# A change to a kernel

A Trainium2 kernel in Tile. Each change is traced through the code before it is run; then its result is given, and at the end why.

## The inputs

From the reference program:

~~~python
D_MODEL = 1024
BATCH = 1
SEQ = 128
DEPTH = 2
DEC_BATCH = 1
DEC_SEQ = 512
PAST_LEN = 128
GRID_W = 64
ROPE_BASE = 10000.0
EPS = 1e-6
Q_BLOCK = 128
H_A = 4
DK_A = 64
DV_A = 128
GATE_RANK = 16
GATE_TAU = 16.0
CHUNK = 64
W_A = H_A * DV_A
H_B = 8
Q_RANK = 384
KV_RANK = 256
NOPE_B = 64
ROPE_B = 32
V_B = 64
QK_B = NOPE_B + ROPE_B
W_B = H_B * V_B
H_C = 4
D_C = 64
W_C = H_C * 2 * D_C
D_FF = 4 * D_MODEL
N_BRANCH = 3
IN_WIDTHS = (H_A * DK_A, H_A * DK_A, W_A, W_A, 2 * GATE_RANK, Q_RANK, KV_RANK, ROPE_B, H_C * 2 * D_C, H_C * 2 * D_C, W_C, N_BRANCH * D_MODEL)
IN_COLS = sum(IN_WIDTHS)
kernel_name = 'hybrid_gla_mla_diff_prefix_dit_step'
~~~

The reference program's inputs, by name, type and shape:

~~~text
x_prompt: float32 [1, 128, 1024]
x_sample: float32 [1, 512, 1024]
state_gla: float32 [1, 2, 2, 4, 64, 128]
cache_mla_ckv: float32 [1, 2, 128, 256]
cache_mla_krope: float32 [1, 2, 128, 32]
cache_diff_k: float32 [1, 2, 128, 4, 2, 64]
cache_diff_v: float32 [1, 2, 128, 4, 128]
c: float32 [1, 1024]
c_ctx: float32 [1024]
w_mod: float32 [2, 1024, 6144]
b_mod: float32 [2, 6144]
g_norm1: float32 [2, 1024]
g_norm2: float32 [2, 1024]
w_in: float32 [2, 1024, 6848]
w_gla_a2: float32 [2, 2, 16, 256]
b_gla_a: float32 [2, 2, 256]
g_gla_out: float32 [2, 128]
g_mla_qa: float32 [2, 384]
g_mla_kva: float32 [2, 256]
w_mla_uq: float32 [2, 384, 768]
w_mla_uk: float32 [2, 256, 512]
w_mla_uv: float32 [2, 256, 512]
g_mla_q: float32 [2, 96]
g_mla_k: float32 [2, 96]
g_diff_q: float32 [2, 64]
g_diff_k: float32 [2, 64]
lam_qk: float32 [2, 4, 64]
g_diff_sub: float32 [2, 128]
w_o_gla: float32 [2, 512, 1024]
w_o_mla: float32 [2, 512, 1024]
w_o_diff: float32 [2, 512, 1024]
w_out: float32 [2, 1024, 1024]
w_mlp1: float32 [2, 1024, 4096]
w_mlp2: float32 [2, 4096, 1024]
~~~

## The kernel

This version passes the check below. Parts that the changes do not touch are left out, as marked.

~~~python
import math
from contextlib import ExitStack, contextmanager
import numpy as np
import concourse.bacc as bacc
import concourse.bass as bass
import concourse.tile as tile
from concourse import mybir
from concourse.bass_utils import run_bass_kernel_spmd
F32 = mybir.dt.float32
F32R = mybir.dt.float32r
I32 = mybir.dt.int32
U8 = mybir.dt.uint8
# ... lines 13 to 18 left out
DEPTH = 2
NL = 512
NP = 128
T = NL + NP
EPS = 1e-6
GRID_W = 64
HALVES = ((0, 256), (256, 640))
# ... lines 26 to 32 stand in the diff
    "rowb": ("tab", 1), "tabmq": ("tab", 1), "tabmk": ("tab", 1), "lampr": ("tab", 1),
    "krn": ("tab", 1), "aan": ("tab", 1), "krg": ("tab", 1), "krc": ("tab", 1), "sskr": ("tab", 1),
# ... lines 35 to 39 left out
    "gla_q": ("gla", 1), "gla_k": ("gla", 1), "gla_es": ("gla", 1), "gla_p": ("gla", 10), "gla_v": ("gla", 5),
# ... lines 41 to 47 stand in the diff
    "tabdq": ("dif", 1), "tabdk": ("dif", 1), "df_q": ("dif", 5), "df_k": ("dfr", 5), "df_v": ("dif", 10),
    "df_sq": ("dif", 1), "df_q0": ("dif", 2), "df_q1": ("dif", 2), "df_k0": ("dif", 2), "df_k1": ("dif", 2), "df_kl": ("dif", 2),
# ... lines 50 to 56 stand in the diff
class Net:
    def __init__(self, nc, tc, a):
        self.nc, self.tc, self.a = nc, tc, a
    def S(self, shape, dt, name):
        pool, bufs = TAGS[name] if name in TAGS else ("small", 2)
        return self.pools[pool].tile(list(shape), dt, name=name, tag=name, bufs=bufs)
    def P(self, shape, name):
        if name not in PSB[self.psn]:
            name = "g"
        return self.ps.tile(list(shape), F32, name=name, tag=name, bufs=PSB[self.psn][name])
    def load_w(self, src, shape):
        nc = self.nc
        c = "wx"[self.turn % 2] if "w2" in self.open else "w"
        self.turn += 1
        raw = self.S(shape, F32, c + "raw")
        nc.sync.dma_start(raw, src)
# ... lines 73 to 79 stand in the diff
        mm = self.nc.tensor.matmul
        mm(out, wh, xh, start=first, stop=False)
        mm(out, wh, xl, start=False, stop=False)
        mm(out, wl, xh, start=False, stop=last)
    def gemm(self, out, ws, hs, c0, c1):
        n = len(hs)
        for k in range(n):
            (wh, wl), (xh, xl) = ws[k], hs[k]
            self.mm3(out, wh, wl, xh[:, c0:c1], xl[:, c0:c1], k == 0, k == n - 1)
# ... lines 89 to 100 left out
        for _ in range(3):
# ... lines 102 to 107 left out
        nc.vector.tensor_tensor(lo, src, hi.bitcast(F32), op=ALU.subtract)
    def fill(self, n):
        while n > 0 and self.fillq:
            if next(self.fillq[0], self) is self:
                self.fillq.pop(0)
            else:
                n -= 1
    @staticmethod
    def drain(g):
        for _ in g:
            pass
# ... lines 119 to 143 left out
    def cond(self):
# ... lines 145 to 147 left out
        th = self.S([128, 16], F32, "cth")
        nc.scalar.activation(th, self.csil, AF.Tanh, scale=0.5)
        nc.vector.scalar_tensor_tensor(self.csil, th, 1.0, self.csil, op0=ALU.add, op1=ALU.mult)
        nc.vector.tensor_scalar(self.csil, self.csil, 0.5, None, op0=ALU.mult)
    def cond_rows(self):
        nc = self.nc
        cb = self.S([128, 2, 1024], F32, "condb")
        for s in range(2):
            for q in range(2):
                p = self.P([128, 512], "g")
                for j in range(4):
                    c = self.csil[:, s * 8 + q * 4 + j:][:, 0:1]
                    nc.tensor.matmul(p[:, j * 128:j * 128 + 128], c.to_broadcast([128, 128]), self.ident)
                nc.scalar.copy(cb[:, s, q * 512:q * 512 + 512], p)
        self.condb = cb
    def mod_tile(self, l, i, buf="modw"):
        nc = self.nc
        w = self.S([128, 1024], F32, buf)
        nc.sync.dma_start(w, self.a["wmod"][l, i])
        for s in range(2):
            junk = self.S([128, 1024], mybir.dt.bfloat16, "mjunk")
            nc.vector.tensor_tensor_reduce(
                out=junk, in0=w, in1=self.condb[:, s], scale=1.0, scalar=0.0,
                op0=ALU.mult, op1=ALU.add, accum_out=self.modv[l][:, i, s:s + 1])
        if i % 4 == 3:
            self.mod_fin(l, i - 3, 4)
    def mod_first(self, b, kind):
        nc = self.nc
        p = self.P([128, 512], "g")
        for j in range(2):
            w = self.S([128, 4, 512], F32, "mraw")
            nc.sync.dma_start(w, self.a["wmods"][kind, b, j])
            for k in range(4):
                nc.tensor.matmul(p[0:2], self.csil[:, j * 4 + k::8], w[:, k], start=(j + k == 0), stop=(j + k == 4))
        row = self.S([2, 512], F32, "mrow")
        nc.scalar.copy(row, p[0:2])
        p = self.P([128, 4, 2], "g")
        for i in range(4):
            nc.tensor.transpose(p[:, i], row[:, i * 128:i * 128 + 128], self.ident[0:2, 0:2])
        i0 = kind * 8 + b * 4
        nc.vector.tensor_copy(self.modv[0][:, i0:i0 + 4], p)
        self.mod_fin(0, i0, 4)
    def mod_fin(self, l, i0, n):
        nc = self.nc
        kind = i0 // 8
# ... lines 193 to 196 left out
        if kind in (1, 4):
# ... lines 198 to 203 left out
    def mod_some(self, n):
        for _ in range(n):
            if self.pending:
                self.mod_tile(*self.pending.pop(0))
    def stat_begin(self):
        self.sq = self.S([128, T], F32, "sqacc")
# ... lines 210 to 226 left out
    def norm_scale(self, half):
# ... lines 228 to 231 left out
        st = bc[:, 384:384 + nt]
# ... lines 233 to 271 left out
    def rope_tables(self, which):
        nc = self.nc
        for nm, g0, n, o in which:
            cs = self.S([128, 4, 2, n], F32, f"tab{nm}")
# ... lines 276 to 286 left out
    def rotate(self, out, x, tab, tt, grp, n, eng):
        cs = self.tab[tab]
        q = n // 4
        t1 = self.S([128, grp, n], F32, f"rt1_{n}")
        t2 = self.S([128, grp, n], F32, f"rt2_{n}")
        eng.tensor_tensor(t1, x, cs[:, tt, 0].unsqueeze(1).to_broadcast([128, grp, n]), op=ALU.mult)
        for b in range(2):
            for hf in range(2):
                i0 = hf * 2 * q + (1 - b) * q
                o0 = hf * 2 * q + b * q
                eng.tensor_tensor(
                    t2[:, :, o0:o0 + q], x[:, :, i0:i0 + q],
                    cs[:, tt, 1, o0:o0 + q].unsqueeze(1).to_broadcast([128, grp, q]), op=ALU.mult)
        eng.tensor_tensor(out, t1, t2, op=ALU.add)
# ... lines 301 to 307 left out
        for tt in range(5):
# ... lines 309 to 315 left out
    def proj_nat(self, l, idx, h, outs, tag=("g", "f")):
        nc = self.nc
        w = [self.load_w(self.a["wn"][l, idx, j], [128, 4, 256]) for j in range(2)]
        ws = [(w[k // 4][0][:, k % 4], w[k // 4][1][:, k % 4]) for k in range(8)]
        for tt in range(5):
            p = self.P([128, 512], tag[tt % len(tag)])
            self.gemm_nat(p[:, :256], ws, h, tt * 128)
            nc.scalar.copy(outs[tt], p[:, :256])
            yield
    def gla_gates(self, l):
# ... lines 326 to 330 left out
        for tt in range(5):
            pt = self.P([128, 512], "gt")
# ... lines 333 to 338 left out
            nc.vector.scalar_tensor_tensor(e[:, tt], m[tt], 2.0, z, op0=ALU.mult, op1=ALU.subtract)
            nc.scalar.activation(e[:, tt], e[:, tt], AF.Exp)
        nc.scalar.activation(e, e, AF.Ln, bias=1.0)
        for tt in range(5):
            nc.vector.tensor_tensor(m[tt], m[tt], e[:, tt], op=ALU.subtract)
        self.g = m
    def gla_qk(self, l, h):
# ... lines 346 to 348 left out
        for hd in range(4):
# ... lines 350 to 356 stand in the diff
                    nc.scalar.mul(self.qd[r:r + 64, hd, c0:c1], p[0:64, :n], 0.125)
                    nc.vector.tensor_copy(self.kd[r:r + 64, hd, c0:c1], p[64:128, :n])
    def gla_r(self, l, h, js):
        nc = self.nc
        for j in js:
            w = self.load_w(self.a["wfm"][l, 4 + j], [128, 8, 128])
# ... lines 363 to 387 left out
    def gla_state(self, l):
        nc = self.nc
        st = self.S([128, 4, 4, 128], F32, "gla_es")
        st = [st[:, c] for c in range(4)]
# ... lines 392 to 416 left out
        for i in range(3):
            for r, c, n in ((0, i, i + 1), (64, 3 - i, 2 - i)):
                for hd in range(4):
                    nc.vector.scalar_tensor_tensor(
                        st[n][r:r + 64, hd], st[c][r:r + 64, hd], et[r:r + 64, c, hd:hd + 1],
                        ds[c][r:r + 64, hd], op0=ALU.mult, op1=ALU.add)
        self.st = st
    def gla_chunk(self, l, c):
        nc = self.nc
        cs = slice(c * 128, c * 128 + 128)
        pi, pf = self.PI[c], self.PF[c]
        q, k = self.qd[:, :, cs], self.kd[:, :, cs]
# ... lines 429 to 431 left out
        for li, h in enumerate(LEVELS + (1,)):
            n = 64 // h
# ... lines 434 to 442 stand in the diff
            k5, q5 = lv(kt, h), lv(qt, h)
            ki, qi = lv(k, h), lv(q, h)
            for r, u in ((0, 1), (64, 0)):
                rs = slice(r, r + 64)
                nc.vector.tensor_tensor(q5[rs, :, :, u], qi[rs, :, :, u], d5[rs, :, :, u], op=ALU.mult)
                if h == 1:
                    nc.scalar.mul(q5[rs, :, :, 1 - u], qi[rs, :, :, 1 - u], 2.0)
                    nc.gpsimd.memset(k5[rs, :, :, u], 0.0)
                    nc.vector.tensor_copy(k5[rs, :, :, 1 - u], ki[rs, :, :, 1 - u])
            if h > 1:
                nc.vector.tensor_tensor(kt, k, dt, op=ALU.mult)
            p = self.P([128, 4, 128], "go")
# ... lines 455 to 468 left out
        for hd in range(4):
# ... lines 470 to 472 left out
        sq = self.S([128, 4, 128], F32, "gla_o")
# ... lines 474 to 481 left out
        for hd in range(4):
            nc.tensor.transpose(p[:, hd], on[:, hd], self.ident)
        y = self.S([128, 4, 128], F32, "ya")
        nc.sync.dma_start(y, self.yr[:, :, cs])
        nc.vector.scalar_tensor_tensor(y, p, self.ghalf, y, op0=ALU.mult, op1=ALU.mult)
        nc.sync.dma_start(self.yd[0][:, :, cs], y)
    def gla_chunks(self, l):
        self.qz = {}
        for h in LEVELS:
# ... lines 491 to 494 left out
            nc.gpsimd.memset(zv[64:128, :, :, 1], 0.0)
# ... lines 496 to 502 stand in the diff
        gens = [self.proj_tail(l, h), self.proj_nat(l, 2, h, self.kvn),
                self.proj_nat(l, 3, h, [q[:, 0:256] for q in self.qdn])]
        for g in gens:
            for _ in range(2):
                next(g)
        for g in gens:
            self.drain(g)
    def mla_latent(self, l):
        nc = self.nc
        ss = self.S([128, 3, 5], F32, "mla_ss")
        for tt in range(5):
# ... lines 514 to 522 left out
        for tt in range(5):
# ... lines 524 to 528 left out
        for i in range(5):
# ... lines 530 to 533 left out
            hi = self.S([128, n], F32R, "latq" if isq else "latk")
# ... lines 535 to 538 left out
            pv = p.rearrange("p a b -> p (a b)")
# ... lines 540 to 553 left out
            else:
                self.ckvT.append((hi, lo))
# ... lines 556 to 560 left out
        nc.scalar.activation(j[:, :32], krc, AF.Square, accum_out=self.sskr[:, 4:5])
        gk = self.row[:, 160:192]
        for tt in range(4):
            self.rotate(self.krg[:, tt:tt + 1], self.krn[:, tt:tt + 1], "mk", tt, 1, 32, nc.gpsimd)
        nc.gpsimd.tensor_tensor(self.krg[:, 4], krc, gk, op=ALU.mult)
        nc.gpsimd.tensor_tensor(self.krg[:, 5], self.krn[:, 4], gk, op=ALU.mult)
    def mla_keys(self, l, grp):
# ... lines 568 to 575 stand in the diff
        rk = self.S([128, 6, 4], F32, "mla_rk")
        rq = self.S([128, 5, 4], F32, "mla_rq")
        self.up[grp] = (qn, kn, rq)
        for kt in range(6):
            p = self.P([128, 512], "g")
            self.gemm_nat(p[:, 0:256], wks, self.ckvT, kt * 128)
# ... lines 582 to 591 stand in the diff
            yield
        self.rsqrt(rk.rearrange("p a b -> p (a b)"), ssk.rearrange("p a b -> p (a b)"), 1.0 / 96, 24)
        for kt in range(6):
# ... lines 595 to 597 left out
                rk[:, kt].unsqueeze(2).to_broadcast([128, 4, 64]), op=ALU.mult)
# ... lines 599 to 617 stand in the diff
                    self.row[:, 128:160].unsqueeze(1).to_broadcast([128, 4, 32]), op=ALU.mult)
            qn.append(q)
            yield
        self.rsqrt(rq.rearrange("p a b -> p (a b)"), ssq.rearrange("p a b -> p (a b)"), 1.0 / 96, 20)
        nc.vector.tensor_scalar(rq, rq, 96.0 ** -0.5, None, op0=ALU.mult)
    def mla_values(self, l, grp):
        nc = self.nc
        w = self.load_w(self.a["wuv"][l, grp], [128, 2, 256])
# ... lines 626 to 636 left out
    def softmax(self, sc, rq, out, tag):
        nc = self.nc
        nm = self.S([128, 1], F32, f"sm_m")
        ax = AX.XY if len(sc.shape) == 3 else AX.X
        nc.vector.tensor_reduce(out=nm, in_=sc, axis=ax, op=ALU.max, negate=True)
        b = self.S([128, 1], F32, f"sm_b")
        nc.vector.tensor_tensor(b, nm, rq, op=ALU.mult)
        s = self.S([128, 1], F32, f"sm_s{tag}")
        nc.scalar.activation(out, sc, AF.Exp, bias=b, scale=rq, accum_out=s)
        return s
    def mla_stack(self, grp, hd):
        nc, gqk = self.nc, self.gqk
        qn, kn, rq = self.up[grp]
        p = self.P([128, 512], "t")
        for tt in range(4):
            nc.tensor.transpose(p[0:96, tt * 128:tt * 128 + 128], qn[tt][:, hd], self.ident)
        qh = self.S([96, T], F32R, "mla_qh")
        ql = self.S([96, T], F32R, "mla_ql")
# ... lines 655 to 658 left out
        for tt in range(4):
            nc.tensor.transpose(p[0:96, tt * 128:tt * 128 + 128], kn[tt][:, hd], self.ident)
        kh = self.S([96, T + 128], F32R, "mla_kh")
        kl = self.S([96, T + 128], F32R, "mla_kl")
# ... lines 663 to 672 left out
        return qh, ql, kh, kl
    def mla_scores(self, grp, hd, qp, stk):
        nc = self.nc
        qh, ql, kh, kl = stk
        rq = self.up[grp][2]
        pts = []
        for qt in (2 * qp, 2 * qp + 1):
            cs = slice(qt * 128, qt * 128 + 128)
            sc = self.P([128, 2, 512], "sc")
            for j in range(2):
                ks = slice(j * 320, j * 320 + 320)
                self.mm3(sc[:, j, 0:320], qh[:, cs], ql[:, cs], kh[:, ks], kl[:, ks], True, True)
            pt = self.S([128, T], F32, "pt")
# ... lines 686 to 698 stand in the diff
            pts.append(pt)
        return pts
    def mla_values_dot(self, hd, qp, pts, pv):
        nc = self.nc
        e, pr = hd % 2, hd // 2
        o = pv[:, qp * 256:qp * 256 + 256]
        for k0 in (0, 2, 4):
# ... lines 706 to 712 left out
            th = self.S([128, 512], F32R, "mla_th")
            tl = self.S([128, 512], F32R, "mla_tl")
            n = nk * 256
            nc.scalar.copy(th[:, :n], p[:, :n])
            nc.vector.tensor_tensor(tl[:, :n], p[:, :n], th[:, :n].bitcast(F32), op=ALU.subtract)
            for i in range(nk):
                kt = k0 + i
                vw = self.vv[kt][:, pr, 2 * e:2 * e + 2].rearrange("p a b -> p (a b)")
                nc.tensor.matmul(o, vw, th[:, i * 256:i * 256 + 256], start=(kt == 0), stop=False)
                nc.tensor.matmul(o, vw, tl[:, i * 256:i * 256 + 256], start=False, stop=(kt == 4))
    def mla_prompt(self, grp, hd, stk, pp):
# ... lines 724 to 731 stand in the diff
    def mla_prompt_dot(self, pr, pp, yb, o):
        nc = self.nc
        p = self.P([128, 512], "t")
        for e in range(2):
            nc.tensor.transpose(p[:, e * 128:e * 128 + 128], pp[:, e], self.ident)
        th = self.S([128, 512], F32R, "mla_th")
        tl = self.S([128, 512], F32R, "mla_tl")
        nc.scalar.copy(th[:, 0:256], p[:, 0:256])
        nc.vector.tensor_tensor(tl[:, 0:256], p[:, 0:256], th[:, 0:256].bitcast(F32), op=ALU.subtract)
# ... lines 741 to 752 stand in the diff
                yb[main:main + 64, 512:640], pv[main:main + 64, cs], tmp[main:main + 64], op=ALU.add)
        nc.sync.dma_start(self.yd[1][:, o], yb)
    def mla_attend(self, l):
        nc = self.nc
        steps = [(g, hd, qp) for g in range(2) for hd in range(4) for qp in range(2)]
        stk = {(0, 0): self.mla_stack(0, 0)}
        pts = {0: self.mla_scores(0, 0, 0, stk[0, 0])}
        ups, later = self.mla_keys(l, 1), None
        for i, (g, hd, qp) in enumerate(steps):
            if qp == 0 and i + 2 < len(steps):
                n = steps[i + 2][:2]
                if n == (1, 0):
                    self.drain(ups)
                stk[n] = self.mla_stack(*n)
            if i + 1 < len(steps):
                n = steps[i + 1]
                pts[i + 1] = self.mla_scores(*n, stk[n[:2]])
            if hd % 2 == 0 and qp == 0:
                yb = self.S([128, T], F32, "yb")
                pp = self.S([128, 2, 128], F32, "mla_pp")
            if qp == 0:
                pv = self.P([128, 512], "y")
                self.mla_prompt(g, hd, stk[g, hd], pp[:, hd % 2])
            self.mla_values_dot(hd, qp, pts.pop(i), pv)
# ... lines 777 to 787 stand in the diff
                nc.scalar.copy(tmp[main:main + 64], pv[oth:oth + 64])
                nc.vector.tensor_tensor(
                    yb[main:main + 64, 0:512], pv[main:main + 64], tmp[main:main + 64], op=ALU.add)
                if hd % 2:
                    later = (hd // 2, pp, yb, g * 2 + hd // 2)
# ... lines 793 to 797 left out
    def diff_proj(self, l, ch, i, h):
        r = [self.S([128, 256], F32, f"df_{'qkv'[i]}") for t in range(5)]
        self.raw[ch, i] = r
        return self.proj_nat(l, 4 + ch * 3 + i, h, r, ("f",) if ch else ("g", "f"))
    def diff_prep(self, l, ch, i):
        nc = self.nc
        x = self.raw[ch, i]
        tab, g0 = (("dq", 0), ("dk", 64))[i]
        ss = self.S([128, 5, 4], F32, "df_ss")
# ... lines 807 to 816 stand in the diff
        for tt in range(5):
            x4 = x[tt].rearrange("p (a b) -> p a b", a=4)
            if tt < 4:
                self.rotate(x4, x4, tab, tt, 4, 64, nc.vector if i == 0 else nc.gpsimd)
            else:
                nc.vector.tensor_tensor(
                    x4, x4, self.row[:, g0:g0 + 64].unsqueeze(1).to_broadcast([128, 4, 64]), op=ALU.mult)
            if i == 1:
                nc.vector.tensor_tensor(
                    x4, x4, r[:, tt].unsqueeze(2).to_broadcast([128, 4, 64]), op=ALU.mult)
        if i == 1:
            nc.sync.dma_start(self.a["o_dk"][l, :, ch * 256:ch * 256 + 256], x[4])
            return
        rq = self.S([128, 5, 4], F32, "df_rq")
        nc.vector.tensor_scalar(rq, r, 0.125, None, op0=ALU.mult)
        self.rqd[ch] = rq
    def diff_heads(self, q, k, hd, kc):
# ... lines 834 to 836 left out
        kl = self.S([128, T + 128], F32R, "df_kl")
        cs = slice(hd * 128, hd * 128 + 128)
        def put_q(p, o, n):
            for c in range(2):
                hi, lo, dst = slice(c * 64, c * 64 + 64), slice(64 - c * 64, 128 - c * 64), qs[c][:, o:o + n]
                nc.scalar.copy(dst[hi], p[hi])
                nc.vector.tensor_tensor(dst[lo], p[hi], dst[hi].bitcast(F32), op=ALU.subtract)
        def put_k(p, o, n):
# ... lines 845 to 851 stand in the diff
            for tt in range(4):
                nc.tensor.transpose(p[:, tt * 128:tt * 128 + 128], x[tt][:, cs], self.ident)
            put(p, 0, 512)
        p = self.P([128, 512], "t")
        nc.tensor.transpose(p[:, 0:128], q[4][:, cs], self.ident)
        nc.tensor.transpose(p[:, 128:256], k[4][:, cs], self.ident)
# ... lines 858 to 860 left out
        return qs, ks, kl
    def diff_product(self, out, stk, c, cs, kk):
        qs, ks, kl = stk
        rs = slice(c * 64, c * 64 + 64)
        self.nc.tensor.matmul(out, qs[c][:, cs], ks[c][:, kk], start=True, stop=False)
        self.nc.tensor.matmul(out, qs[c][rs, cs], kl[rs, kk], start=False, stop=True)
    def diff_scores(self, hd, qp, stk, rq, s0):
        As = []
        for qt in (2 * qp, 2 * qp + 1):
            cs = slice(qt * 128, qt * 128 + 128)
            ps_, ss_ = [], []
            for c in range(2):
                sc = self.P([128, 2, 512], "sc")
                for j in range(2):
                    self.diff_product(sc[:, j, 0:320], stk, c, cs, slice(j * 320, j * 320 + 320))
                pt = self.S([128, T], F32, f"pd{c}")
# ... lines 877 to 882 left out
    def diff_dot(self, hd, qp, As, vs, py):
# ... lines 884 to 886 left out
        for k0 in (0, 2, 4):
# ... lines 888 to 895 left out
            nc.scalar.copy(at[:, :nk * 256], p[:, :nk * 256])
# ... lines 897 to 901 left out
    def diff_prompt(self, hd, stk, rq, s0):
        nc = self.nc
# ... lines 904 to 912 stand in the diff
        nc.tensor.transpose(p[:, 0:128], pps[0], self.ident)
        at = self.S([128, 128], F32, "df_atp")
        nc.scalar.copy(at, p[:, 0:128])
# ... lines 916 to 922 left out
    def diff_attend(self, l, h):
        nc = self.nc
        steps = [(ch, hd, qp) for ch in range(2) for hd in range(2) for qp in range(2)]
        kcs, vcs, stk, s0, pts = {}, {}, {}, {}, {}
# ... lines 927 to 944 left out
        for i, (ch, hd, qp) in enumerate(steps):
# ... lines 946 to 953 left out
            v = self.raw[ch, 2]
            if hd == 0 and qp == 0:
                s_p = self.S([128, 2], F32, "df_sp")
                yc = [self.S([128, T], F32, "yc") for _ in range(2)]
                ats = []
            if qp == 0:
                py = self.P([128, 4, 128], "y")
                ats.append(self.diff_prompt(hd, stk[ch, hd], self.rqd[ch], s_p[:, hd:hd + 1]))
            self.diff_dot(hd, qp, pts.pop(i), v[0:4] + [vcs[ch]], py)
# ... lines 963 to 969 stand in the diff
            if qp == 1:
                later.append(self.diff_out(l, py, s0[ch, hd], 4, [yc[hd]]))
            if hd == 1 and qp == 1:
                yp = self.P([128, 2, 128], "t")
                for e in range(2):
# ... lines 975 to 982 stand in the diff
        nc = self.nc
        nc.vector.tensor_copy(s0, ss_[0])
        rt = self.S([128, 1], F32, "df_rt")
        nc.vector.reciprocal(rt, ss_[1])
        nc.vector.tensor_scalar(rt, rt, ss_[0], self.nlam, op0=ALU.mult, op1=ALU.mult)
        nc.vector.scalar_tensor_tensor(p0, p1, rt, p0, op0=ALU.mult, op1=ALU.add)
    def diff_out(self, l, py, s0, n, out):
        nc = self.nc
        yn = self.S([128, 4, 128], F32, "df_yn")
        nc.scalar.copy(yn[:, :n], py)
        r0 = self.S([128, n], F32, f"df_r0{n}")
        nc.vector.reciprocal(r0, s0)
        sq = self.S([128, 4, 128], F32, "df_ysq")
# ... lines 996 to 1049 left out
    def merge(self, l, b, h):
        nc = self.nc
        if b == 0:
            self.ys = {}
            self.drain(self.merge_in(0))
# ... lines 1055 to 1060 left out
        for m in range(8):
# ... lines 1062 to 1067 left out
            wo = self.load_w(self.a["wo"][l, b, m], [128, 4, 128])
            ws = [(wo[0][:, k], wo[1][:, k]) for k in range(4)]
            if b == 2:
                mh = self.S([128, T], F32R, "mh")
                ml = self.S([128, T], F32R, "ml")
                outs.append((mh, ml))
            for i, (c0, c1) in enumerate(HALVES):
# ... lines 1075 to 1078 left out
                if b:
# ... lines 1080 to 1088 stand in the diff
        c0 = HALVES[half][0]
        for p0, p1, s in PARTS[half]:
            self.nc.vector.scalar_tensor_tensor(
                dst[:, p0:p1], p[:, p0 - c0:p1 - c0], self.moda[l][:, kind * 8 + m, s:s + 1], src[:, p0 - o:p1 - o],
                op0=ALU.mult, op1=ALU.add)
    def order(self, head, tail):
        out = [(m, i) for i in range(2) for m in range(head)]
        out += [(m, i) for m in range(head, 8 - tail) for i in range(2)]
        return out + [(m, i) for i in range(2) for m in range(8 - tail, 8)]
    def out_proj(self, l, ms, xsrc):
        self.stat_begin()
# ... lines 1100 to 1107 stand in the diff
                wts[m] = [(w[0][:, k], w[1][:, k]) for k in range(8)]
            c0, c1 = HALVES[i]
            xin = self.S([128, 384], F32, "xin")
            self.nc.sync.dma_start(xin[:, :c1 - c0], xsrc(m)[:, c0:c1])
            p = self.P([128, 512], "g")
            self.gemm(p[:, :c1 - c0], wts[m], ms, c0, c1)
# ... lines 1114 to 1127 stand in the diff
                    hid[i] = (self.S([128, T], F32R, "uh"), self.S([128, T], F32R, "ul"))
                uh, ul = hid[i]
                c0, c1 = HALVES[half]
# ... lines 1131 to 1133 left out
                r = self.S([128, 384], F32, "relu")
                nc.scalar.activation(r[:, :n], p[:, :n], AF.Relu)
# ... lines 1136 to 1149 stand in the diff
                    wts[m] = [(w[0][:, k], w[1][:, k]) for k in range(8)]
# ... lines 1151 to 1154 left out
                if i and j < 3:
                    self.mod_some(1)
                if j == 3 and not last:
                    self.stat_add(xs[m], i)
                if j == 3:
                    dst = self.a["o_x"][:, m] if last else self.xs_dram[:, m]
                    nc.sync.dma_start(dst[:, c0:c1], xs[m][:, c0:c1])
# ... lines 1162 to 1164 left out
    def pool(self, *names, side=None, space=None):
        with ExitStack() as st:
            kw = {} if space is None else {"space": space}
            for n in names:
                p = st.enter_context(self.tc.tile_pool(name=n, bufs=1, side=side, reuse_waits="tile", **kw))
                self.pools[n] = p
                self.open.add(n)
                st.callback(self.open.discard, n)
            yield p
    def psum(self, name):
        st = ExitStack()
        self.ps = st.enter_context(self.pool(name, space=PSUM))
        self.psn = name
# ... lines 1178 to 1184 stand in the diff
            dr = op(tc.tile_pool(name="dr", bufs=1, space=DRAM))
# ... lines 1186 to 1195 left out
            nx.enter_context(self.pool("nrm", "st", "mj"))
# ... lines 1197 to 1218 stand in the diff
            self.consts2()
            for l in range(DEPTH):
                for st in (nx, xp):
                    st.close()
                xp, nx, pm, w2 = self.layer(l, self.h, w2, pm)
            for st in (nx, xp, pm, w2):
                st.close()
    def layer(self, l, h, w2, ps):
# ... lines 1227 to 1234 left out
        self.ftag = "ff"
        self.mid, self.fillq, self.early, self.up, self.raw, self.rqd = False, [], set(), {}, {}, {}
        fl, lat, latT, mla = ExitStack(), ExitStack(), ExitStack(), ExitStack()
# ... lines 1238 to 1240 left out
        self.fillq.append(self.gla_r(l, h, range(4)))
# ... lines 1242 to 1250 stand in the diff
        w2.close()
        mla.enter_context(self.pool("yb", "att", "mla"))
        self.fill(1)
# ... lines 1254 to 1266 stand in the diff
        ps = self.psum("pgla")
        self.gla_gates(l)
# ... lines 1269 to 1283 stand in the diff
        self.drain(self.diff_proj(l, 0, 0, h))
        self.diff_prep(l, 0, 1)
# ... lines 1286 to 1292 stand in the diff
        for g in self.fillq:
            g.close()
        for st in (dif, ps, dfr):
# ... lines 1296 to 1302 stand in the diff
        if l + 1 < DEPTH:
            self.pending += [(l + 1, i) for i in range(48)]
        if self.pending:
            w2.enter_context(self.pool("mj", side="right"))
# ... lines 1307 to 1310 left out
        if self.pending:
            self.cond_rows()
        self.merge(l, 0, h)
        self.merge(l, 1, h)
        mrb.close()
# ... lines 1316 to 1328 stand in the diff
def _rope_tables():
# ... lines 1330 to 1360 left out
def _layout(i):
# ... lines 1362 to 1376 left out
    ch = [w[:, :, 512:768], w[:, :, 768:1024], w[:, :, 1952:2208], w[:, :, 1568:1824]]
# ... lines 1378 to 1380 left out
    ch = np.stack(ch, 1)
# ... lines 1382 to 1415 left out
    st = g["state_gla"][0]
    d["state"] = np.ascontiguousarray(st.transpose(0, 1, 3, 2, 4).reshape(DEPTH, 128, 4, 128))
# ... lines 1418 to 1423 left out
    d["tri"] = np.triu(np.full((128, 128), 1.0 / 16.0, f))
# ... lines 1425 to 1444 stand in the diff
}
def _build(nc, tc, a):
    Net(nc, tc, a).run()
def _unlayout(r):
    x = r["o_x"].transpose(1, 0, 2).reshape(D, T).T
    st = r["o_st"].reshape(DEPTH, 2, 64, 4, 128).transpose(0, 1, 3, 2, 4)[None]
    ckv = r["o_ckv"].transpose(0, 3, 2, 1).reshape(1, DEPTH, 128, 256)
    return (
        np.ascontiguousarray(x[NL:])[None], np.ascontiguousarray(x[:NL])[None], np.ascontiguousarray(st),
# ... lines 1454 to 1467 left out
~~~

## The check

Each version is built for the chip and then run in the instruction-level simulator with its race detector on. The run must end, and the outputs must be finite and agree with the reference within bounds. A version can fail by a data race, a semaphore race, a deadlock, NaN or inf, wrong values, a read of memory that it has not written, or a refusal by the build. The simulator fills memory that was never written with NaN and refuses most reads of bytes that still belong to an earlier tile. Tile gives a tile its slot at its first write; tiles of one tag take their slots in the order in which the code first writes them, while other ready work may be reordered; a deadlock over slots is found when the kernel is built.

## Change 1, to the kernel above

~~~diff
--- before.py
+++ after.py
@@ -26,7 +26,13 @@
 PARTS = (((0, 256, 0),), ((256, 512, 0), (512, 640, 1)))
 LEVELS = (64, 32, 16, 8, 4, 2)
 VEC = 32
-MB = (2, 4)
+MLA_KEYS = (0, 0, 0, 3, 4, 4, 0, 0, 0, 0, 0, 0, 0, 0, 0, 0)
+MLA_FILL = (1, 0, 1, 0, 0, 0, 1, 1, 1, 1, 1, 1, 1, 1, 1, 1)
+DIFF_FILL = (0, 2)
+MERGE_MODS = ((1, 1, 1, 1, 1, 1, 1, 1), (0, 1, 0, 1, 0, 1, 0, 1), (1, 1, 1, 1, 0, 0, 0, 0))
+OUT_MODS = (2, 2, 2, 2, 0, 0, 0, 0)
+MERGE_AHEAD = 3
+SKEW = (3, 6, 3)
 TAGS = {
     "wraw": ("w", 2), "whi": ("w", 3), "wlo": ("w", 3), "xraw": ("w2", 1), "xhi": ("w2", 3), "xlo": ("w2", 3), "hh": ("h", 8), "hl": ("h", 8),
     "sm_m": ("small", 4), "sm_b": ("small", 4), "sm_s0": ("small", 4), "sm_s1": ("small", 4), "sm_r": ("small", 4),
@@ -41,7 +47,7 @@
     "wa2": ("gla", 1), "aT": ("gla", 2), "gla_t0": ("gla", 2), "gla_t1": ("gla", 2),
     "gla_t2": ("gla", 2), "gla_A": ("gla", 2), "gla_o": ("gla", 2),
     **{f"gla_z{h}": ("gla", 1) for h in LEVELS},
-    "mla_sq": ("mla", 1), "mla_v": ("mla", 6), "mla_kn": ("mla", 6), "mla_qn": ("mla", 5),
+    "mla_sq": ("mla", 1), "mla_v": ("mla", 6), "mla_kn": ("mla", 9), "mla_qn": ("mla", 5),
     "mla_pp": ("mla", 2), "mla_qh": ("mla", 2), "mla_ql": ("mla", 2), "mla_kh": ("mla", 2), "mla_kl": ("mla", 2),
     "pt": ("att", 4), "mla_th": ("mla", 2), "mla_tl": ("mla", 2), "mla_tmp": ("mla", 1), "mla_tmp2": ("mla", 1),
     "rt1_32": ("tab", 1), "rt2_32": ("tab", 1), "rt1_64": ("dif", 1), "rt2_64": ("dif", 1),
@@ -50,7 +56,7 @@
     "df_kc": ("dif", 2), "df_vc": ("dif", 2), "df_at": ("dif", 3), "df_pp0": ("dif", 1), "df_pp1": ("dif", 1),
     "df_atp": ("dif", 2), "df_ysq": ("dif", 1), "df_yn": ("dif", 2),
     "yin": ("mrg", 2), "yh": ("mrg", 4), "oyh": ("mrb", 4), "oyl": ("mrb", 4), "yl": ("mrg", 4), "th": ("mrg", 2), "mh": ("mo", 8), "ml": ("mo", 8),
-    "xin": ("xin", 3), "mjunk": ("mj", 1), "condb": ("mj", 1), "modw": ("mj", 1), "mraw": ("st", MB[0]), "sraw": ("st", MB[1]), "maskf": ("st", 2), "mrow": ("st", 2), "uh": ("mlp", 8), "ul": ("mlp", 8), "relu": ("mlp", 3),
+    "xin": ("xin", 3), "mjunk": ("mj", 1), "condb": ("mj", 1), "modw": ("mj", 1), "mraw": ("st", 2), "sraw": ("st", 4), "maskf": ("st", 2), "mrow": ("st", 2), "uh": ("mlp", 8), "ul": ("mlp", 8), "relu": ("mlp", 3),
 }
 PSB = {"pn": {"g": 6, "n": 2}, "pgla": {"g": 2, "go": 4, "gt": 2}, "patt": {"g": 2, "f": 1, "sc": 2, "y": 1}}
 ROW = 448
@@ -73,7 +79,7 @@
         hi = self.S(shape, F32R, c + "hi")
         lo = self.S(shape, F32R, c + "lo")
         nc.scalar.copy(hi, raw)
-        eng = nc.gpsimd if WP[self.phase][self.turn % 2] else nc.vector
+        eng = nc.gpsimd if self.pool_lo else nc.vector
         eng.tensor_tensor(lo, raw, hi.bitcast(F32), op=ALU.subtract)
         return hi, lo
     def mm3(self, out, wh, wl, xh, xl, first, last):
@@ -350,7 +356,7 @@
             w = self.load_w(self.a["wfm"][l, hd], [128, 8, 128])
             ws = [(w[0][:, k], w[1][:, k]) for k in range(8)]
             for c0, c1 in HALVES:
-                p = self.P([128, 512], QT[hd % 2])
+                p = self.P([128, 512], ("g", "go")[hd % 2])
                 n = c1 - c0
                 self.gemm(p[:, :n], ws, h, c0, c1)
                 for r in (0, 64):
@@ -434,9 +440,8 @@
             dt = self.S([128, 4, 128], F32, "gla_t0")
             mid = lv(pi, h)[:, :, :, 0, h - 1:h].to_broadcast([128, 4, n, h])
             d5, f5 = lv(dt, h), lv(pf, h)
-            for hd in range(1):
-                nc.gpsimd.tensor_tensor(d5[:, :, :, 1], f5[:, :, :, 1], mid, op=ALU.subtract)
-                nc.gpsimd.tensor_tensor(d5[:, :, :, 0], mid, f5[:, :, :, 0], op=ALU.subtract)
+            nc.gpsimd.tensor_tensor(d5[:, :, :, 1], f5[:, :, :, 1], mid, op=ALU.subtract)
+            nc.gpsimd.tensor_tensor(d5[:, :, :, 0], mid, f5[:, :, :, 0], op=ALU.subtract)
             nc.scalar.activation(dt, dt, AF.Exp)
             kt = self.S([128, 4, 128], F32, "gla_t1")
             qt = self.qz[h] if h > 1 else self.S([128, 4, 128], F32, "gla_t2")
@@ -496,7 +501,7 @@
             self.qz[h] = z
         for c in range(5):
             self.gla_chunk(l, c)
-            self.fill(FG)
+            self.fill(3)
     def mla_down(self, l, h):
         self.qdn = [self.S([128, 384], F32, "qdn") for t in range(5)]
         self.kvn = [self.S([128, 256], F32, "kvn") for t in range(5)]
@@ -568,8 +573,6 @@
         nc = self.nc
         wk = self.load_w(self.a["wuk"][l, grp], [128, 2, 256])
         wks = [(wk[0][:, k], wk[1][:, k]) for k in range(2)]
-        wq = [self.load_w(self.a["wuq"][l, grp, :, a:b], [128, b - a, 384]) for a, b in ((0, 2), (2, 3))]
-        wqs = [(wq[k // 2][0][:, k % 2], wq[k // 2][1][:, k % 2]) for k in range(3)]
         qn, kn = [], []
         ssq = self.S([128, 5, 4], F32, "mla_ssq")
         ssk = self.S([128, 6, 4], F32, "mla_ssk")
@@ -582,10 +585,7 @@
             k = self.S([128, 4, 96], F32, "mla_kn")
             nc.scalar.copy(k[:, :, 0:64], p[:, 0:256].rearrange("p (a b) -> p a b", a=4))
             sq = self.S([128, 4, 96], F32, "mla_sq")
-            if OA:
-                nc.scalar.activation(sq[:, :, 0:64], p[:, 0:256].rearrange("p (a b) -> p a b", a=4), AF.Square)
-            else:
-                nc.gpsimd.tensor_tensor(sq[:, :, 0:64], k[:, :, 0:64], k[:, :, 0:64], op=ALU.mult)
+            nc.scalar.activation(sq[:, :, 0:64], p[:, 0:256].rearrange("p (a b) -> p a b", a=4), AF.Square)
             nc.vector.tensor_reduce(out=ssk[:, kt], in_=sq[:, :, 0:64], axis=AX.X, op=ALU.add)
             nc.vector.tensor_scalar(ssk[:, kt], ssk[:, kt], self.sskr[:, kt:kt + 1], None, op0=ALU.add)
             kn.append(k)
@@ -599,19 +599,18 @@
             nc.gpsimd.tensor_tensor(
                 k[:, :, 64:96], self.krg[:, kt:kt + 1].to_broadcast([128, 4, 32]),
                 rk[:, kt].unsqueeze(2).to_broadcast([128, 4, 32]), op=ALU.mult)
+        wq = [self.load_w(self.a["wuq"][l, grp, :, a:b], [128, b - a, 384]) for a, b in ((0, 2), (2, 3))]
+        wqs = [(wq[k // 2][0][:, k % 2], wq[k // 2][1][:, k % 2]) for k in range(3)]
         for tt in range(5):
             p = self.P([128, 512], "g")
             self.gemm_nat(p[:, :384], wqs, self.qdT, tt * 128)
             q = self.S([128, 4, 96], F32, "mla_qn")
             nc.scalar.copy(q.rearrange("p a b -> p (a b)"), p[:, :384])
             sq = self.S([128, 4, 96], F32, "mla_sq")
-            if OA:
-                nc.scalar.activation(sq.rearrange("p a b -> p (a b)"), p[:, :384], AF.Square)
-            else:
-                nc.gpsimd.tensor_tensor(sq, q, q, op=ALU.mult)
+            nc.scalar.activation(sq.rearrange("p a b -> p (a b)"), p[:, :384], AF.Square)
             nc.vector.tensor_reduce(out=ssq[:, tt], in_=sq, axis=AX.X, op=ALU.add)
             if tt < 4:
-                self.rotate(q[:, :, 64:96], q[:, :, 64:96], "mq", tt, 4, 32, nc.gpsimd if OR else nc.vector)
+                self.rotate(q[:, :, 64:96], q[:, :, 64:96], "mq", tt, 4, 32, nc.vector)
             else:
                 nc.vector.tensor_tensor(
                     q[:, :, 64:96], q[:, :, 64:96],
@@ -686,13 +685,7 @@
             s = self.softmax(sc[:, :, 0:320], rq[:, qt, hd:hd + 1], pt.rearrange("p (a b) -> p a b", a=2), 0)
             rs = self.S([128, 1], F32, "sm_r")
             nc.vector.reciprocal(rs, s)
-            if OB == 1 and qt % 2:
-                nc.scalar.mul(pt, pt, rs)
-            elif OB == 2 and qt % 2:
-                nc.vector.tensor_scalar(pt, pt, rs, None, op0=ALU.mult)
-            elif OB == 3:
-                (nc.scalar.mul(pt, pt, rs) if qt % 2 else nc.vector.tensor_scalar(pt, pt, rs, None, op0=ALU.mult))
-            elif OB == 4:
+            if qt % 2:
                 nc.scalar.mul(pt, pt, rs)
             else:
                 nc.gpsimd.tensor_scalar(pt, pt, rs, None, op0=ALU.mult)
@@ -724,8 +717,8 @@
         nc = self.nc
         qh, ql, kh, kl = stk
         sc = self.P([128, 512], "t")
-        self.mm3(sc[:, 0:PW], qh[:, 512:640], ql[:, 512:640], kh[:, 768 - PW:768], kl[:, 768 - PW:768], True, True)
-        s = self.softmax(sc[:, PW - 128:PW], self.up[grp][2][:, 4, hd:hd + 1], pp, 0)
+        self.mm3(sc[:, 0:256], qh[:, 512:640], ql[:, 512:640], kh[:, 512:768], kl[:, 512:768], True, True)
+        s = self.softmax(sc[:, 128:256], self.up[grp][2][:, 4, hd:hd + 1], pp, 0)
         rs = self.S([128, 1], F32, "sm_r")
         nc.vector.reciprocal(rs, s)
         nc.vector.tensor_scalar(pp, pp, rs, None, op0=ALU.mult)
@@ -741,12 +734,12 @@
         pv = self.P([128, 512], "t")
         for e in range(2):
             vw = self.vv[5][:, pr, 2 * e:2 * e + 2].rearrange("p a b -> p (a b)")
-            ps = slice(e * 256, e * 256 + PV)
-            nc.tensor.matmul(pv[:, ps], vw, th[:, e * (256 - PV):e * (256 - PV) + PV], start=True, stop=False)
-            nc.tensor.matmul(pv[:, ps], vw, tl[:, e * (256 - PV):e * (256 - PV) + PV], start=False, stop=True)
+            ps = slice(e * 256, e * 256 + 256)
+            nc.tensor.matmul(pv[:, ps], vw, th[:, 0:256], start=True, stop=False)
+            nc.tensor.matmul(pv[:, ps], vw, tl[:, 0:256], start=False, stop=True)
         for e in range(2):
             main, oth = (0, 64) if e == 0 else (64, 0)
-            cs = slice(e * (128 + PV), e * (128 + PV) + 128)
+            cs = slice(e * 384, e * 384 + 128)
             tmp = self.S([128, 128], F32, "mla_tmp2")
             nc.scalar.copy(tmp[main:main + 64], pv[oth:oth + 64, cs])
             nc.vector.tensor_tensor(
@@ -777,11 +770,9 @@
             if later:
                 self.mla_prompt_dot(*later)
                 later = None
-            n = UR[i] if i < 8 else 0
-            for _ in range(n):
+            for _ in range(MLA_KEYS[i]):
                 next(ups, None)
-            if not n:
-                self.fill(FM[i % 2])
+            self.fill(MLA_FILL[i])
             if qp == 1:
                 main, oth = (0, 64) if hd % 2 == 0 else (64, 0)
                 tmp = self.S([128, 512], F32, "mla_tmp")
@@ -807,10 +798,7 @@
         for tt in range(5):
             sq = self.S([128, 4, 64], F32, "df_sq")
             x4 = x[tt].rearrange("p (a b) -> p a b", a=4)
-            if OD:
-                nc.scalar.activation(sq, x4, AF.Square)
-            else:
-                nc.gpsimd.tensor_tensor(sq, x4, x4, op=ALU.mult)
+            nc.scalar.activation(sq, x4, AF.Square)
             nc.vector.tensor_reduce(out=ss[:, tt], in_=sq, axis=AX.X, op=ALU.add)
         r = self.S([128, 5, 4], F32, "df_r")
         self.rsqrt(r.rearrange("p b c -> p (b c)"), ss.rearrange("p b c -> p (b c)"), 1.0 / 64, 20)
@@ -845,7 +833,7 @@
             for c in range(2):
                 hi, oth, dst = slice(c * 64, c * 64 + 64), slice(64 - c * 64, 128 - c * 64), ks[c][:, o:o + n]
                 nc.scalar.copy(dst[hi], p[hi])
-                (nc.scalar.copy if KE[c] else nc.vector.tensor_copy)(dst[oth], p[hi])
+                nc.scalar.copy(dst[oth], p[hi])
                 nc.vector.tensor_tensor(kl[hi, o:o + n], p[hi], dst[hi].bitcast(F32), op=ALU.subtract)
         for x, put in ((q, put_q), (k, put_k)):
             p = self.P([128, 512], "t")
@@ -904,9 +892,9 @@
         pps, ss_ = [], []
         for c in range(2):
             sc = self.P([128, 512], "t")
-            self.diff_product(sc[:, 0:PW], stk, c, slice(512, 640), slice(768 - PW, 768))
+            self.diff_product(sc[:, 0:256], stk, c, slice(512, 640), slice(512, 768))
             pt = self.S([128, 128], F32, f"df_pp{c}")
-            ss_.append(self.softmax(sc[:, PW - 128:PW], rq[:, 4, hd * 2 + c:hd * 2 + c + 1], pt, c))
+            ss_.append(self.softmax(sc[:, 128:256], rq[:, 4, hd * 2 + c:hd * 2 + c + 1], pt, c))
             pps.append(pt)
         self.diff_mix(pps[0], pps[1], ss_, s0)
         p = self.P([128, 512], "t")
@@ -963,7 +951,7 @@
             if ch == 0:
                 for _ in range(5):
                     next(nxt, None)
-            self.fill(FD[ch])
+            self.fill(DIFF_FILL[ch])
             for f in later:
                 f()
             later = []
@@ -975,8 +963,8 @@
                     nc.tensor.matmul(yp[:, e], ats[e], v[4][:, e * 128:e * 128 + 128])
                 later.append(self.diff_out(l, yp, s_p, 2, yc))
                 later.append(lambda ch=ch, yc=yc: store(ch, yc))
-        self.ftag = FT
-        self.fill(FE)
+        self.ftag = "fg"
+        self.fill(1)
         for f in later:
             f()
     def diff_mix(self, p0, p1, ss_, s0):
@@ -1080,9 +1068,9 @@
                     nc.gpsimd.tensor_tensor(mg[m][:, c0:c1], mg[m][:, c0:c1], t[:, c0:c1], op=ALU.add)
                 if b == 2:
                     self.split(mg[m][:, c0:c1], n, mh[:, c0:c1], ml[:, c0:c1])
-            if m >= MG:
+            if m >= MERGE_AHEAD:
                 next(nxt, None)
-            self.mod_some(int(ML[b][m]))
+            self.mod_some(MERGE_MODS[b][m])
         self.drain(nxt)
         return outs
     def add_res(self, l, kind, m, half, p, src, dst, o=0):
@@ -1100,8 +1088,8 @@
         xs = [self.S([128, T], F32, "x") for k in range(8)]
         wts = {}
         self.norm_begin()
-        for m, i in self.order(0, SK[0]):
-            if (m, i) == (8 - SK[0], 1):
+        for m, i in self.order(0, SKEW[0]):
+            if (m, i) == (8 - SKEW[0], 1):
                 self.norm(l, 1, xs, 0)
             if m not in wts:
                 w = self.load_w(self.a["wout"][l, m], [128, 8, 128])
@@ -1114,14 +1102,14 @@
             self.add_res(l, 2, m, i, p, xin, xs[m], c0)
             self.stat_add(xs[m], i)
             if i and l == 0:
-                self.mod_some(int(ML[3][m]))
+                self.mod_some(OUT_MODS[m])
         self.norm(l, 1, xs, 1)
         return xs
     def mlp(self, l, xs, h, last):
         nc = self.nc
         for j in range(4):
             hid, wts = [None] * 8, {}
-            for i, half in self.order(SK[1] if j == 0 else 0, 0):
+            for i, half in self.order(SKEW[1] if j == 0 else 0, 0):
                 if i not in wts:
                     w = self.load_w(self.a["w1"][l, j * 8 + i], [128, 8, 128])
                     wts[i] = [(w[0][:, k], w[1][:, k]) for k in range(8)]
@@ -1136,14 +1124,14 @@
                 nc.scalar.activation(uh[:, c0:c1], r[:, :n], AF.Square)
                 nc.gpsimd.tensor_tensor(r[:, :n], r[:, :n], r[:, :n], op=ALU.mult)
                 nc.vector.tensor_tensor(ul[:, c0:c1], r[:, :n], uh[:, c0:c1].bitcast(F32), op=ALU.subtract)
-                if half and (j or i >= MI):
-                    self.mod_some(1 if j else MJ)
+                if half:
+                    self.mod_some(1)
             wts = {}
             if j == 3 and not last:
                 self.stat_begin()
                 self.norm_begin()
-            for m, i in self.order(0, SK[2] if j == 3 and not last else 0):
-                if j == 3 and not last and (m, i) == (8 - SK[2], 1):
+            for m, i in self.order(0, SKEW[2] if j == 3 and not last else 0):
+                if j == 3 and not last and (m, i) == (8 - SKEW[2], 1):
                     self.norm(l + 1, 0, xs, 0)
                 if m not in wts:
                     w = self.load_w(self.a["w2"][l, j, m], [128, 8, 128])
@@ -1178,7 +1166,7 @@
         return st
     def run(self):
         nc, tc, a = self.nc, self.tc, self.a
-        self.pools, self.open, self.turn, self.phase = {}, set(), 0, 0
+        self.pools, self.open, self.turn, self.pool_lo = {}, set(), 0, True
         with ExitStack() as top:
             op = top.enter_context
             self.cst = op(tc.tile_pool(name="cst", bufs=1))
@@ -1197,22 +1185,19 @@
             pm = self.psum("pn")
             xs = [self.S([128, T], F32, "x") for k in range(8)]
             self.stat_begin()
-            for b, kind in SO[0]:
-                self.mod_first(b, kind)
+            self.mod_first(0, 1)
             for k in range(8):
                 nc.sync.dma_start(xs[k], a["x"][:, k])
                 for i in range(2):
                     self.stat_add(xs[k], i)
-            if SO[1]:
-                self.cond_rows()
-            for b in SO[1]:
-                for i in range(4):
-                    self.mod_tile(0, b * 4 + i, "sraw")
+            self.cond_rows()
+            for i in range(4):
+                self.mod_tile(0, i, "sraw")
             self.norm_begin()
             for half in range(2):
                 self.norm_scale(half)
-            for b, kind in SO[2]:
-                self.mod_first(b, kind)
+            self.mod_first(1, 1)
+            self.mod_first(1, 0)
             for k in (0, 4):
                 for half in range(2):
                     self.norm_apply(0, 0, xs, half, range(k, k + 4))
@@ -1242,9 +1227,9 @@
         self.fillq.append(self.gates_early(l, 0, h, range(8)))
         self.fillq.append(self.gates_early(l, 1, h, range(8)))
         self.fillq.append(self.gates_early(l, 2, h, range(8)))
-        self.phase = 0
+        self.pool_lo = True
         self.mla_down(l, h)
-        self.phase = 1
+        self.pool_lo = False
         self.fill(4)
         self.mla_latent(l)
         lat.close()
@@ -1254,13 +1239,12 @@
         self.drain(self.mla_keys(l, 0))
         self.fill(1)
         self.mla_values(l, 0)
-        self.fill(2)
+        self.fill(1)
         ps.close()
         ps = self.psum("patt")
         self.mla_attend(l)
         for st in (mla, latT, ps):
             st.close()
-        self.phase = 2
         dfr, gla, dif = ExitStack(), ExitStack(), ExitStack()
         dfr.enter_context(self.pool("dfr", side="right"))
         gla.enter_context(self.pool("gla"))
@@ -1269,15 +1253,14 @@
         self.gla_qk(l, h)
         self.v = [self.S([128, 512], F32, "gla_v") for t in range(5)]
         for i in range(2):
-            self.drain(self.proj_nat(l, i, h, [v[:, i * 256:i * 256 + 256] for v in self.v], VT))
+            self.drain(self.proj_nat(l, i, h, [v[:, i * 256:i * 256 + 256] for v in self.v], ("g", "go")))
         self.gla_prefix(l)
         self.gla_state(l)
-        self.fill(2)
+        self.fill(3)
         self.gla_chunks(l)
         self.drain(self.diff_proj(l, 0, 1, h))
         for st in (gla, ps):
             st.close()
-        self.phase = 3
         dif.enter_context(self.pool("dif"))
         ps = self.psum("patt")
         self.rope_tables((("dq", 0, 64, 0), ("dk", 64, 64, 0)))
@@ -1286,7 +1269,7 @@
         self.diff_prep(l, 0, 0)
         self.drain(self.diff_proj(l, 0, 2, h))
         nc.sync.dma_start(self.a["o_dv"][l, :, 0:256], self.raw[0, 2][4])
-        self.fill(2)
+        self.fill(3)
         self.diff_attend(l, h)
         while self.mid:
             self.fill(1)
@@ -1296,7 +1279,6 @@
             st.close()
         fl.close()
         pm = self.psum("pn")
-        self.phase = 4
         w2 = ExitStack()
         xp, mo, nrm, xin, mrg, mrb = (ExitStack() for _ in range(6))
         self.pending = [(l, i) for i in range(16, 48)] if l == 0 else []
@@ -1316,13 +1298,11 @@
         mo.enter_context(self.pool("mo"))
         ms = self.merge(l, 2, h)
         mrg.close()
-        self.phase = 5
         w2.enter_context(self.pool("w2", side="right"))
         xin.enter_context(self.pool("xin"))
         xs = self.out_proj(l, ms, (lambda m: a["x"][:, m]) if l == 0 else (lambda m: self.xs_dram[:, m]))
         xin.close()
         mo.close()
-        self.phase = 6
         with self.pool("mlp"):
             self.mlp(l, xs, self.h, l + 1 == DEPTH)
         return xp, nrm, pm, w2
@@ -1425,20 +1405,6 @@
     d["mask"] = _level_masks()
     d["rope"] = _rope_tables()
     return d
-OA, OB, PW, PV = 1, 1, 256, 256
-MI, MJ = 0, 1
-MG = 4
-SO = (((0, 1),), (0,), ((1, 1), (1, 0)))
-OD = 1
-UR = (0, 0, 0, 0, 6, 5, 1, 0)
-OR = 0
-KE = (1, 1)
-QT, VT, FT = ("g", "go"), ("g", "go"), "fg"
-FM, FG, FD, FE = (1, 1), 3, (0, 2), 1
-ML = ("11111111", "01010101", "11110000", "22220000")
-WP = ((1, 1), (0, 0), (0, 0), (0, 0), (0, 0), (0, 0), (0, 0))
-SK = (4, 6, 4)
-TCKW = {}
 _OUTS = {
     "o_x": (128, 8, T), "o_st": (DEPTH, 128, 4, 128), "o_ckv": (DEPTH, 128, 2, 128),
     "o_kr": (DEPTH, 128, 32), "o_dk": (DEPTH, 128, 512), "o_dv": (DEPTH, 128, 512),
~~~

### Trace

**1. The hunks, in order.**
- Constants: `MLA_KEYS`, `MLA_FILL`, `DIFF_FILL`, `MERGE_MODS`, `OUT_MODS`, `MERGE_AHEAD`, `SKEW` arrive; `MB` goes.
- `TAGS`: `mla_kn` 6 to 9; `mraw`, `sraw` become literal 2 and 4.
- `load_w`: engine by `self.pool_lo`, not `WP[self.phase]`.
- `gla_qk`, `gla_chunk`, `gla_chunks`: literal tags, one-trip loop removed, `fill(3)`.
- `mla_keys`: `wq` loads move below the key loop; squares on ScalarE; rotate on VectorE.
- `mla_scores`, `mla_prompt`, `mla_prompt_dot`: branches and slices written out.
- `mla_attend`: new schedule of `next(ups)` and `fill`.
- `diff_prep`, `put_k`, `diff_prompt`, `diff_attend`: literals.
- `merge`: look-ahead starts at m=3 instead of 4. `out_proj`, `mlp`: tails of 3 instead of 4.
- `run`, `layer`: `SO` unrolled, `phase` becomes `pool_lo`, three fill counts move. Old constants deleted, `TCKW` too.

**2. Literals against the old constants.** `PW`=256: `768 - PW` is 512 and `PW - 128` is 128, so `kh[:, 512:768]` and `sc[:, 128:256]` are the old slices. `PV`=256: `e * (256 - PV)` is 0, and `e * (128 + PV)` is 384e. `OB`=1: odd `qt` goes to `nc.scalar.mul`, even to the Pool `tensor_scalar` on `pt`, as now written. `OA`=`OD`=1 give ScalarE squares, reading PSUM in `mla_keys`, which ScalarE may do. `OR`=0 gives `nc.vector`; `KE`=(1,1) gives two scalar copies. `QT`, `VT`, `FG`, `FD`, `FT`, `FE` agree. None of these moves an instruction.

**3. `pool_lo`.** Old `WP` chose Pool only in phase 0. Phase was 0 from `run` up to the end of `mla_down`, and again in layer 1 from the line before `mla_down`. New: True in `run`, True before `mla_down`, False after. During the later phases both give VectorE. The attribute is set in `run` before any `load_w`. Same engine for every load.

**4. Opening modulation.** Old `SO`: `mod_first(0, 1)`; then `cond_rows` and tiles 0 to 3 into `sraw`; then `mod_first(1, 1)`, `mod_first(1, 0)`. The new lines are these in this order. Indices 0 to 3 come from the tiles, 8–11, 12–15 and 4–7 from `mod_first`. Complete.

**5. The keys schedule.** `mla_keys` shows a yield per key tile (6) and per query tile (5), eleven. `steps` has index 4 = (0,2,0), 6 = (0,3,0), 8 = (1,0,0). At even i the stack of `steps[i + 2]` is emitted first, so `mla_stack(0, 3)` comes at i=4 and `drain(ups)` at i=6. `MLA_KEYS` pulls 3 at i=3, 4 at i=4, 4 at i=5: eleven, and the drain finishes `rq`. Every part of `self.up[1]` is therefore written before `mla_stack(1, 0)`.

**6. Can the earlier start jam `mla_kn`?** At i=3 three group-1 key tiles are written while all six group-0 tiles still await the transposes of `mla_stack(0, 3)`. Six slots would leave PE queued behind a tile whose slot is freed by later PE work. Demand is 6 + 3 = 9, and the tag now has 9. At i=4 the stack is emitted, then key tiles 3, 4, 5 are written: they need group-0 slots, whose last readers are already ahead of them. No cycle.

**7. `mla_qn`, five slots.** The fourth pull at i=4 runs `rsqrt`, finishes the keys, loads `wq` and writes the first group-1 `mla_qn`. Group 0's query tiles were last read by `mla_stack(0, 3)`, earlier in that same step. The other four follow at i=5. `mla_rq` of group 0 is still read by scores through i=6; group 1's is first written in the i=6 drain. Its tag's count is in left-out lines or defaults to 2; its write time relative to readers is not earlier than before (the old drain also came at i=6).

**8. Weight slots, `whi`/`wlo` = 3.** Question: may a fill generator hold a weight across its yield while `wk` and two `wq` are live? Formerly all three were loaded at the generator's start. Now `wk` has its last reader in the key loop before `wq` is loaded. With one weight held by a fill: held, `wk`, first `wq` fill three slots; the second `wq` takes the slot freed by `wk`. At most three live at once. `MLA_FILL` is 0 at i=3, 4, 5, so no fill enters while the generator is paused. The bodies of the fill generators are left out, so one held weight is an assumption, but the demand of `mla_keys` itself fell from 3 to 2.

**9. Fill totals.** Old before `gla_chunks`: 4+1+1+2, then 13 in `mla_attend` (i=0–3 and 7–15), then 2: 23. New: 4+1+1+1+12+3 = 22. `gla_chunk` reads `self.yr`, which `gla_r`, first of the printed queue entries, presumably writes. It has four j and is 22 units ahead; its yields are left out. Up to `diff_attend`: old 23+15+2 = 40, new 22+15+3 = 40. From there on the generators stand where they stood. Before `diff_proj(l, 0, 1, h)` the position differs by one: its two weights plus one held are three.

**10. Moving the load in source order.** The `wq` tiles are written and read inside one resumption and later ones; the names `wq`, `wqs` are bound before the `tt` loop. Semaphores come from Tile. Fine.

**11. Tails of 3.** `order(0, 3)`: (0,0),(0,1)…(4,1), then (5,0),(6,0),(7,0),(5,1),(6,1),(7,1). `norm(..., 0)` is tested at (5,1), after all eight half-0 `stat_add` calls. Live weights in the tail: three, against four before, over 3+3 slots of `w` and `w2`. `OUT_MODS` is spent by m=3, so indices 16 to 39 (merge 8+4+4, then 8) are emitted before the norm at (5,1). In `mlp` at j=3, h is last read by the first loop, so the next layer's norm at (5,1) overwrites nothing still to be read by later code.

**12. `mod_some` counts.** `MI`=0 made the old test always true and `MJ` was 1. Pending 80 − 24 = 56; the `mlp` takes 8·4 + 8·3 = 56 before the j=3 second loop. Unchanged.

**13. Merge look-ahead.** `nxt` starts one m earlier and is drained anyway. `yh` for branch 2, if it shares with branch 0, is written during merge 1, after branch 0's readers; branch 1 would use `oyh`. The generator's body is left out; the printed tag counts show no overlap made worse by one m.

**14. Space and names.** Growth is 3 · 4·96·4 = 4608 bytes per partition while `mla` is open. The total cannot be formed, as several pools' tags are left out. A rough sum of h 40960, w 32768, `mla`/`att`/`yb` about 86000 and latents about 27600 is near 187 KB before tables and constants, against about 213 KB. No printed line left standing uses a deleted constant; `TCKW` has no printed use at all, and unseen lines are not guessed at.

**15. Weighing.** Nothing found fails. The riskiest new access is the write of group-1 `mla_kn` tiles at i=3, closed by `"mla_kn": ("mla", 9)` together with the 3 in `MLA_KEYS[3]`. What remains is space for 4608 bytes and a deadlock through unseen fill bodies, both unlikely. The forecast is a pass.

Verdict before the run: it passes the check (chance of passing: 86 in 100).

### Result

The version passed the check.

## Why change 1 passed

A near version read memory that it had not written, or went out of bounds:

~~~text
RuntimeError: Attempt to read data for sbuf tensor moda1_91 (id: 13) accessed memory that's uninitialized
~~~

From that version to this one:

~~~diff
--- before.py
+++ after.py
@@ -1125,5 +1125,5 @@
                 nc.gpsimd.tensor_tensor(r[:, :n], r[:, :n], r[:, :n], op=ALU.mult)
                 nc.vector.tensor_tensor(ul[:, c0:c1], r[:, :n], uh[:, c0:c1].bitcast(F32), op=ALU.subtract)
-                if half and (j or i):
+                if half:
                     self.mod_some(1)
             wts = {}
~~~

The tight place is the count of modulation tiles in layer 0. `self.pending` holds 32 + 48 = 80 entries. `MERGE_MODS` takes 8 + 4 + 4 and `OUT_MODS` takes 8, so 56 reach `mlp`. There `if half:` with `self.mod_some(1)` takes 4·8 = 32, and `if i and j < 3:` takes 3·8 = 24: exactly 56. Nothing is spare, since the j=3 second loop takes none, and layer 1 starts with `self.pending = ... if l == 0 else []`.

The near version's `if half and (j or i):` skips one call, at j=0, i=0. Then 55 are taken and entry (1, 47) is dropped. `mod_tile` calls `mod_fin` only when `i % 4 == 3`, so the group 44 to 47 of layer 1 is never finished. Layer 1 later reads `self.moda[l][:, kind * 8 + m, s:s + 1]` in `add_res`, and the message names `moda1_91` as uninitialized. Kind 5 as the reader is likely; the call and the body of `mod_fin` are left out.

The count comes from the code; the rule against reading unwritten memory comes from the checker's statement and the message. In the old kernel `MI`=0 and `MJ`=1 gave the same 56.

On a chip. No chip run of this version is shown, and a pass in the simulator leaves that open.

The trace in hindsight. The forecast was right. Step 12 decided it: 80 − 24 = 56 against 32 + 24 = 56, recounted and exact. It called the count unchanged without saying that the margin is zero, and step 15 named the `mla_kn` write as the riskiest instead; nine slots against 6 + 3 tiles is right too. Step 8 assumed one held weight in a fill generator, step 9 presumed that `gla_r` writes `self.yr`, step 13 left the body of `nxt` open, and step 14 could not form the space total. The pass does not prove these guesses, but the build found room and no deadlock.

To carry over. When constants that schedule work from a queue are rewritten, add up every take against the entries queued, and check whether leftovers are dropped or drained. Here one skipped `mod_some(1)` leaves the group of indices 44 to 47 of a later layer unfinished.
